# A change to a kernel

A Trainium2 kernel in Tile for eight cores. Each change is traced through the code before it is run; then its result is given, and at the end why.

## The inputs

From the reference program:

~~~python
D_MODEL = 1024
BATCH = 1
SEQ = 1024
DEPTH = 1
D_CONV = D_MODEL // 2
CONV_WIDTH = 31
M_INNER = D_MODEL // 2
M_HEADS = 4
M_HEAD_DIM = M_INNER // M_HEADS
QK_CONV_WIDTH = 4
CHUNK = 64
N_GROUPS = 4
E_PER_GROUP = 8
N_EXPERTS = N_GROUPS * E_PER_GROUP
TOP_K = 2
D_EXPERT = D_MODEL // 2
EXPERT_ROWS = 128
RMS_EPS = 1e-6
LN_EPS = 1e-5
IN_WIDTHS = (D_CONV, D_CONV, M_INNER, M_INNER, M_INNER, M_INNER, M_HEADS, M_HEADS, D_MODEL, D_MODEL)
D_IN = 2 * D_CONV + 4 * M_INNER + 2 * M_HEADS + 2 * D_MODEL
kernel_name = "hybrid_conformer_mlstm_hmoe_adaln"
_drawn_inputs = setup_float32
def setup_float32(seed: int = 0) -> dict:
    key = jax.random.key(0)
    ks = jax.random.split(key, 32)
    L, D = DEPTH, D_MODEL
    def nrm(k, shape, scale):
        return jax.random.normal(k, shape, jnp.float32) * scale
    b_if = jnp.concatenate([
        nrm(ks[6], (L, M_HEADS), 0.1),
        jnp.linspace(3.0, 6.0, M_HEADS, dtype=jnp.float32)[None, :] + nrm(ks[7], (L, M_HEADS), 0.1)], axis=-1)
    return {
        "x": nrm(ks[0], (BATCH, SEQ, D), 1.0),
        "c": nrm(ks[1], (BATCH, D), 1.0),
        "w_ada": nrm(ks[2], (L, D, 6 * D), 0.5 * D ** -0.5),
        "b_ada": nrm(ks[3], (L, 6 * D), 0.02),
        "g_norm1": 1.0 + nrm(ks[4], (L, D), 0.02),
        "w_in": nrm(ks[5], (L, D, D_IN), D ** -0.5),
        "b_if": b_if,
        "conv_dw_w": nrm(ks[8], (L, CONV_WIDTH, D_CONV), CONV_WIDTH ** -0.5),
        "conv_dw_b": nrm(ks[9], (L, D_CONV), 0.02),
        "conv_ln_g": 1.0 + nrm(ks[10], (L, D_CONV), 0.02),
        "conv_ln_b": nrm(ks[11], (L, D_CONV), 0.02),
        "w_conv_out": nrm(ks[12], (L, D_CONV, D), D_CONV ** -0.5),
        "qk_conv_w": nrm(ks[13], (L, QK_CONV_WIDTH, 2 * M_INNER), QK_CONV_WIDTH ** -0.5),
        "qk_conv_b": nrm(ks[14], (L, 2 * M_INNER), 0.02),
        "m_norm_g": 1.0 + nrm(ks[15], (L, M_INNER), 0.02),
        "w_m_out": nrm(ks[16], (L, M_INNER, D), M_INNER ** -0.5),
        "w_out": nrm(ks[17], (L, D, D), D ** -0.5),
        "g_norm2": 1.0 + nrm(ks[18], (L, D), 0.02),
        "w_rg": nrm(ks[19], (L, D, N_GROUPS), D ** -0.5),
        "b_rg": nrm(ks[20], (L, N_GROUPS), 0.01),
        "w_re": nrm(ks[21], (L, D, N_EXPERTS), D ** -0.5),
        "b_re": nrm(ks[22], (L, N_EXPERTS), 0.01),
        "w_e_gate": nrm(ks[23], (L, N_EXPERTS, D, D_EXPERT), D ** -0.5),
        "w_e_up": nrm(ks[24], (L, N_EXPERTS, D, D_EXPERT), D ** -0.5),
        "w_e_down": nrm(ks[25], (L, N_EXPERTS, D_EXPERT, D), D_EXPERT ** -0.5),
        "g_final": 1.0 + nrm(ks[26], (D,), 0.02),
    }
def setup_float32(seed=0):
    import zlib
    import numpy as np
    out = dict(_drawn_inputs(seed))
    spreads = {}
    factors = {'b_ada': 2.913,
     'g_norm1': 8.0,
     'conv_dw_b': 8.0,
     'conv_ln_g': 8.0,
     'conv_ln_b': 8.0,
     'qk_conv_b': 8.0,
     'm_norm_g': 8.0,
     'g_norm2': 5.55,
     'b_rg': 8.0,
     'b_re': 8.0,
     'g_final': 2.8}
    for name, (base, spread) in spreads.items():
        noise = np.random.default_rng([zlib.crc32(name.encode()), seed]).standard_normal(out[name].shape)
        drawn = base * np.exp(spread * noise) if base else spread * noise
        out[name] = __import__('jax').numpy.asarray(drawn.astype(out[name].dtype))
    for name, factor in factors.items():
        out[name] = (out[name] * factor).astype(out[name].dtype)
    return out
def setup_inputs():
    return {k: jnp.asarray(v).astype(jnp.bfloat16) for k, v in setup_float32(0).items()}
~~~

## The kernel

This version passes the check below. Parts that the changes do not touch are left out, as marked.

~~~python
import numpy as np
import concourse.bass as bass
from concourse import mybir
RG = [list(range(8))]
NEG = -1.0e30
def input_shard_spec():
    return {}
def _const_table():
    t = np.zeros((128, 384), np.float32)
    p = np.arange(128)
    t[:, 0:128] = np.eye(128)
    t[:, 128:256] = (p[:, None] <= p[None, :])
# ... lines 13 to 31 left out
def kernel(tc, ins, outs):
    nc = tc.nc
    bf, f32, f16, fr = (mybir.dt.bfloat16, mybir.dt.float32, mybir.dt.float16, mybir.dt.float32r)
    i32, u32 = mybir.dt.int32, mybir.dt.uint32
    AF, OP, AX = mybir.ActivationFunctionType, mybir.AluOpType, mybir.AxisListType
    V, S, G, T = nc.vector, nc.scalar, nc.gpsimd, nc.tensor
    ds = bass.ds
# ... lines 39 to 41 left out
    head = (pid >> 1).with_bounds(min_val=0, max_val=3)
    x, w_in = ins["x"], ins["w_in"]
    def bcast(ap, n):
        return ap.unsqueeze(len(ap.shape)).to_broadcast(list(ap.shape) + [n])
# ... lines 46 to 50 left out
    with (
        tc.sbuf_pool(name="keep", bufs=1) as K,
        tc.psum_pool(name="ps", bufs=8) as PS,
        tc.tile_pool(name="dr", bufs=1, space=bass.MemoryType.DRAM) as DR,
    ):
        def ps(shape, dt, name):
            return PS.tile(shape, dt, name=name, tag="b")
        F_ = tc.sbuf_pool(name="pf", bufs=1, side="right")
        PF = F_.__enter__()
        A = tc.sbuf_pool(name="pa", bufs=1)
        PA = A.__enter__()
        X_ = tc.sbuf_pool(name="px", bufs=1)
        PX = X_.__enter__()
        pidg = nc.gpsimd.partition_id()
        headg = (pidg >> 1).with_bounds(min_val=0, max_val=3)
# ... lines 66 to 68 left out
        def ld(dst, src, eng=None):
            return (eng or nc.sync).dma_start(out=dst, in_=src)
# ... lines 71 to 79 left out
        def ldw(o, n, c0, eng):
            return ld(wr[:, :, o:o + n], w_in[0][:, ds(c0, n)].rearrange("(k p) c -> p k c", p=128), eng)
# ... lines 82 to 90 left out
        for j in range(8):
            xt = PX.tile([128, 1024], bf, name="xt", bufs=7)
            xld.append(ld(xt[:], x[0][128 * j:128 * j + 128, :], nc.sync))
            xts.append(xt)
# ... lines 95 to 118 left out
        ld(bif8[:], ins["b_if"][0:1, :].to_broadcast([128, 8]))
        brt = PA.tile([128, 36], bf, name="brt")
        ld(brt[:, 0:4], ins["b_rg"][0:1, :].to_broadcast([128, 4]))
        ld(brt[:, 4:36], ins["b_re"][0:1, :].to_broadcast([128, 32]))
# ... lines 123 to 127 left out
        wts = []
        def load_expert(pool, e, offs=None):
            out, dmas = [], []
            for q, (nm, key, kt, n) in enumerate((("wg", "w_e_gate", 8, 512), ("wu", "w_e_up", 8, 512), ("wd", "w_e_down", 4, 1024))):
                kw = {} if offs is None else {"offset": offs + 8192 * q}
                t = pool.tile([128, kt, n], bf, name=f"{nm}{e}", **kw)
                src = ins[key][0][ds(pid + 8 * e, 1)].rearrange("o (k p) f -> p (o k) f", p=128)
                for h in range(2):
                    sl = slice(h * kt // 2, (h + 1) * kt // 2)
                    dmas.append(ld(t[:, sl, :], src[:, sl, :]))
                out.append(t)
            wts.append(out)
# ... lines 140 to 147 left out
        ybufs = [DR.tile([1024, 512], bf, name=f"ybuf{h}") for h in range(2)]
        zt = PA.tile([128, 64], bf, name="zt")
        V.memset(zt[:], 0.0)
        for yb in ybufs:
            ld(yb[:].rearrange("(p a) (b f) -> p (a b) f", p=128, f=64), zt[:].unsqueeze(1).to_broadcast([128, 64, 64]))
        idf, tri, stri = ct[:, 0:128], ct[:, 128:256], ct[:, 256:384]
        idb = K.tile([128, 128], bf, name="idb")
        V.tensor_copy(idb[:], idf)
        nhf = K.tile([128, 8], f32, name="nhf")
        V.memset(nhf[:], -0.5)
        def rsq(out, ms, n=1):
            G.tensor_tensor(out, ms, nhf[:, 0:n], op=OP.pow)
        cols = K.tile([128, 128], f32, name="cols")
        prc = ps([128, 8], bf, "prc")
        T.transpose(prc[:], rowsA[0:8, :], idb[0:8, 0:8])
# ... lines 163 to 173 left out
            pm = ps([128, n, 2], f32, "pm" + name)
# ... lines 175 to 187 left out
        T.transpose(pr[:], rowsA[:], idb[0:64, 0:64])
# ... lines 189 to 192 left out
        xT = PX.tile([128, 8, 1024], fr, name="xT")
        def x_tile(j):
            S.activation(junk[:], xts[j][:], AF.Square, accum_out=ss[:, j:j + 1])
            px = ps([128, 8, 128], bf, "px")
            for k in range(8):
                T.transpose(px[:, k, :], xts[j][:, 128 * k:128 * k + 128], idb[:])
            V.tensor_copy(xT[:, :, 128 * j:128 * j + 128], px[:])
        def rstd_half(h):
            c = slice(4 * h, 4 * h + 4)
            i = G.tensor_scalar(rstd[:, c], ss[:, c], 1.0 / 1024, 1e-6, op0=OP.mult, op1=OP.add)
# ... lines 203 to 205 left out
        def rbc_half(h):
            p1 = ps([128, 512], f32, "p1")
            for j4 in range(4):
                j = 4 * h + j4
                T.matmul(p1[:, 128 * j4:128 * j4 + 128], rstd[:, j:j + 1].to_broadcast([128, 128]), idf, start=True, stop=True)
            S.copy(rbc[:, 512 * h:512 * h + 512], p1[:])
# ... lines 212 to 225 left out
        V.tensor_tensor(ifm[:], wr[:, :, 832:840].rearrange("p k (a b) -> p k a b", a=2),
                        pts[:, 4:12].rearrange("p (a b) -> p a b", a=2).unsqueeze(1).to_broadcast([128, 8, 2, 4]), op=OP.mult)
        ifs = PA.tile([128, 8, 2], f32, name="ifs")
        V.tensor_reduce(ifs[:], ifm[:], axis=AX.X, op=OP.add)
# ... lines 230 to 236 left out
        for k in range(8):
            l = sh16[:, k:k + 1].to_broadcast([128, 128])
            T.matmul(pt_[:, 0:448], l, wr[:, k, 384:832], start=k == 0, stop=k == 7)
        for k in range(8):
            l = sh16[:, k:k + 1].to_broadcast([128, 128])
            T.matmul(pt_[:, 448:450], l, ifb[:, k, :], start=k == 0, stop=k == 7)
        S.copy(sht[:, 0:450], pt_[:])
# ... lines 244 to 248 left out
        V.tensor_copy(vt[:, :, 128:130], cst[:].unsqueeze(1).to_broadcast([128, 8, 2]))
        gsend = PA.tile([128, 8, 320], f16, name="gsend")
        ift = PA.tile([128, 8, 4], f32, name="ift")
        def setup_columns():
            prb = ps([128, 64], bf, "prb")
            T.transpose(prb[:], rowsB[:], idb[0:64, 0:64])
# ... lines 255 to 265 left out
            V.tensor_reduce(qkb[:], cols[:, 78:86].rearrange("p (g w) -> p g w", g=2), axis=AX.X, op=OP.add)
# ... lines 267 to 270 left out
            V.tensor_copy(dw2[:].rearrange("p (d c) -> p d c", d=2), dww[0:32, :].unsqueeze(1).to_broadcast([32, 2, 64]))
            T.matmul(pw[:], dw2[:], idb[0:32, 0:32], start=True, stop=True)
# ... lines 273 to 279 left out
            G.tensor_tensor(D[0:64], idf[0:64, 0:64].unsqueeze(1).to_broadcast([64, 16, 64]), bcast(wp[0:64, :], 64), op=OP.mult)
            G.tensor_tensor(D[64:128], idf[64:128, 64:128].unsqueeze(1).to_broadcast([64, 16, 64]), bcast(wp[64:128, :], 64), op=OP.mult)
            dqs = []
            for g in range(2):
                dq = PA.tile([128, 4, 128], f16, name=f"dq{g}")
                G.tensor_tensor(dq[:], idf.unsqueeze(1).to_broadcast([128, 4, 128]), bcast(cols[:, 78 + 4 * g:82 + 4 * g], 128), op=OP.mult)
                dqs.append(dq)
# ... lines 287 to 290 left out
        for j in range(8):
# ... lines 292 to 303 left out
            for k in range(8):
                T.matmul(pz[:], xT[:, k, 128 * j:128 * j + 128], wt[:, k, :], start=k == 0, stop=k == 7)
            zj = PX.tile([128, 452], f32, name="zj", bufs=2)
            V.scalar_tensor_tensor(zj[:], pz[:], rstd[:, j:j + 1], sht[:], op0=OP.mult, op1=OP.add)
            S.activation(gsend[:, j, :], zj[:, 128:448], AF.Tanh, scale=0.5)
            S.copy(vt[:, j, 0:128], zj[:, 0:128])
            G.tensor_copy(ift[:, j, :], zj[:, 448:452])
# ... lines 311 to 313 left out
        for h in range(2):
            hs = slice(512 * h, 512 * h + 512)
            pz = ps([128, 512], f32, "pz")
            for k in range(8):
                T.matmul(pz[:], wc[:, k, 256:384], xT[:, k, hs], start=k == 0, stop=k == 7)
            tz = PX.tile([128, 512], f32, name="tz", bufs=2)
            V.tensor_tensor(tz[:], pz[:], rbc[:, hs], op=OP.mult)
            tb = PX.tile([64, 512], f32, name="tb", bufs=2)
# ... lines 322 to 324 left out
            S.copy(U[64:128, 33 + 512 * h:545 + 512 * h], U[0:64, 32 + 512 * h:544 + 512 * h])
        qk = []
        for g in range(2):
            raw = PA.tile([128, 1032], f16, name=f"raw{g}")
            V.tensor_copy(raw[:, 0:8], nsh[:, g:g + 1].to_broadcast([128, 8]))
            qk.append(raw)
        def qk_half(g, h):
            pz = ps([128, 512], f32, "pz")
            for k in range(8):
                T.matmul(pz[:], wc[:, k, 128 * g:128 * g + 128], xT[:, k, 512 * h:512 * h + 512], start=k == 0, stop=k == 7)
# ... lines 335 to 338 left out
        V.tensor_reduce(bia[:], bsel[:], axis=AX.X, op=OP.add)
# ... lines 340 to 374 left out
        S.copy(csend[:], pcv[:])
        ptm = ps([8, 8], f32, "ptm")
        T.matmul(ptm[:], cm[:, 127:128].to_broadcast([8, 8]), idf[0:8, 0:8], start=True, stop=True)
# ... lines 378 to 380 left out
        sl = PA.tile([8, 8], f32, name="sl")
        V.tensor_scalar(sl[:], tri[0:8, 0:8], -1.0, 1.0, op0=OP.mult, op1=OP.add)
        V.tensor_tensor(tms[:], ptm[:], sl[:], op=OP.mult)
        pmx = PA.tile([8, 1], f32, name="pmx")
        V.tensor_reduce(pmx[:], tms[:], axis=AX.X, op=OP.max)
# ... lines 386 to 395 left out
        S.copy(nmb[:], pnm[:])
# ... lines 397 to 404 left out
        for a in range(2):
            V.tensor_tensor(dgA[:, a, :].rearrange("p (i t) -> p i t", i=4), nmb[:].rearrange("p (i t) -> p i t", i=4),
                            pt[:, 12 + 128 * a:140 + 128 * a].unsqueeze(1).to_broadcast([128, 4, 128]), op=OP.add)
        grcv = K.tile([128, 8, 320], f16, name="grcv")
        exch(grcv[:], gsend[:], "R p S f -> S p R f", "rearrange")
# ... lines 410 to 420 left out
        W_ = tc.sbuf_pool(name="pw", bufs=1, side="right", reuse_waits="tile")
        PW = W_.__enter__()
        Y_ = tc.sbuf_pool(name="py", bufs=1, reuse_waits="tile")
        PY = Y_.__enter__()
        wco = PW.tile([128, 4, 1024], bf, name="wco", offset=0)
        ld(wco[:], ins["w_conv_out"][0].rearrange("(k p) c -> p k c", p=128))
# ... lines 427 to 430 left out
        for s in range(8):
# ... lines 432 to 437 left out
            Es.append(E)
        qT = PA.tile([128, 512], f16, name="qT")
        kT = PA.tile([128, 1024], f16, name="kT")
        for g in range(2):
            dq = dqs[g]
            for h in range(2):
# ... lines 444 to 446 left out
                if g == 1:
                    S.activation(kT[:, 512 * h:512 * h + 512], pq[:], AF.Silu, bias=qkb[:, 1:2])
                else:
                    qs = PY.tile([128, 2, 2, 128], f32, name="qs", bufs=2)
                    S.activation(qs[:].rearrange("p a b c -> p (a b c)"), pq[:], AF.Silu, bias=qkb[:, 0:1])
                    q0 = PY.tile([128, 2, 128], f32, name="q0", bufs=2)
# ... lines 453 to 460 left out
            T.matmul(pS[:, 0:n], kT[:, 128 * s:128 * s + 128], qT[:, 128 * i0:512], start=True, stop=True)
            V.tensor_tensor(P[s][:], pS[:, 0:n], Es[s][:], op=OP.mult)
        hs_ = PY.tile([128, 8, 128], f32, name="hs_")
        pav = [ps([128, 2, 130], f32, "pav") for _ in range(2)]
        for i in range(4):
            for s in range(2 * i + 2):
                o = 128 * (i - s // 2)
                T.matmul(pav[i // 2][:, i % 2, :], P[s][:, o:o + 128], vt[:, s, :], start=s == 0, stop=s == 2 * i + 1)
        den = PY.tile([128, 4], f32, name="den")
        for a in range(2):
            V.tensor_copy(den[:, 2 * a:2 * a + 2], pav[a][:, :, 128])
        V.scalar_tensor_tensor(den[:], den[:], -1.0, den[:], op0=OP.mult, op1=OP.max)
        V.tensor_tensor(den[:], den[:], flo[:], op=OP.max)
        V.reciprocal(den[:], den[:])
        dpar = PY.tile([128, 2, 4], f32, name="dpar")
        for a in range(2):
            V.tensor_scalar(dpar[:, a, :], den[:], pts[:, 2 + a:3 + a], None, op0=OP.mult)
        for i in range(4):
            for a in range(2):
                if a:
                    S.activation(hs_[:, 2 * i + a, :], pav[i // 2][:, i % 2, 0:128], AF.Copy, scale=dpar[:, a, i:i + 1])
                else:
                    V.tensor_scalar(hs_[:, 2 * i + a, :], pav[i // 2][:, i % 2, 0:128], dpar[:, a, i:i + 1], None, op0=OP.mult)
        hrcv = K.tile([128, 8, 128], f32, name="hrcv")
        hwait = exch(hrcv[:], hs_[:], "R p S f -> S p R f", "rearrange")
        wrt = K.tile([128, 8, 36], f32, name="wrt")
        G.tensor_copy(wrt[:], wrt_b[:])
        brf = K.tile([128, 36], f32, name="brf")
        G.tensor_copy(brf[:], brt[:])
        Y_.__exit__(None, None, None)
        A.__exit__(None, None, None)
        K2_ = tc.sbuf_pool(name="keep2", bufs=1, reuse_waits="tile")
        K2 = K2_.__enter__()
        B_ = tc.sbuf_pool(name="pb", bufs=1, reuse_waits="tile")
        PB = B_.__enter__()
        after(load_expert(PW, 1, 40960), hwait)
        W2_ = tc.sbuf_pool(name="pw2", bufs=1, side="right", reuse_waits="tile")
        PW2 = W2_.__enter__()
        after(load_expert(PW2, 2), hwait)
        def row_bc(dst, m):
            for h in range(2):
                pb = ps([128, 512], f32, "pb")
                for k4 in range(4):
                    k = 4 * h + k4
                    T.matmul(pb[:, 128 * k4:128 * k4 + 128], bc[:, m, k:k + 1].to_broadcast([128, 128]), idf, start=True, stop=True)
                (S.copy if h else V.tensor_copy)(dst[:, 512 * h:512 * h + 512], pb[:])
# ... lines 507 to 512 stand in the diff
            V.bn_aggr(out, st[:])
        mv = PB.tile([128, 2], f32, name="mv")
        layer_stats(crcv[:].rearrange("p r c -> p (r c)"), 512, mv[:], "c")
        rs = PB.tile([128, 1], f32, name="rs")
        V.tensor_scalar(rs[:], mv[:, 1:2], 1e-5, None, op0=OP.add)
        rsq(rs[:], rs[:])
        un = PB.tile([128, 512], f32, name="un")
        V.tensor_scalar(un[:], crcv[:].rearrange("p r c -> p (r c)"), mv[:, 0:1], rs[:], op0=OP.subtract, op1=OP.mult)
        pu = ps([128, 4, 128], f32, "pu")
        uT = PB.tile([128, 4, 128], f32, name="uT")
        uh = PB.tile([128, 2, 4, 128], bf, name="uh")
        for k in range(4):
            T.transpose(pu[:, k, :], un[:, 128 * k:128 * k + 128], idf)
        for k in range(4):
# ... lines 527 to 532 stand in the diff
        mh = PB.tile([128, 4, 2], f32, name="mh")
        for h in range(4):
            layer_stats(hm[:, h, :], 128, mh[:, h, :], "h")
        rh = PB.tile([128, 4], f32, name="rh")
        V.tensor_scalar(rh[:], mh[:, :, 1], 1e-5, None, op0=OP.add)
        rsq(rh[:], rh[:], 4)
        for h in range(4):
            V.tensor_scalar(hm[:, h, :], hm[:, h, :], mh[:, h, 0:1], rh[:, h:h + 1], op0=OP.subtract, op1=OP.mult)
        ho = PB.tile([128, 512], f32, name="ho")
        V.scalar_tensor_tensor(ho[:].rearrange("p (r c) -> p r c", r=8), grcv[:, :, 256:320], 1.0,
                               hm[:].rearrange("p h c -> p (h c)").rearrange("p (r c) -> p r c", r=8), op0=OP.add, op1=OP.mult)
        ph = ps([128, 4, 128], f32, "ph")
        hT = PB.tile([128, 2, 4, 128], bf, name="hT")
        for k in range(4):
            T.transpose(ph[:, k, :], ho[:, 128 * k:128 * k + 128], idf)
        mg5 = PB.tile([128, 4], f32, name="mg5")
        V.tensor_scalar(mg5[:], cols[:, 72:76], 0.5, None, op0=OP.mult)
        V.tensor_tensor(hT[:, 0], ph[:], bcast(mg5[:], 128), op=OP.mult)
        for k in range(4):
            V.scalar_tensor_tensor(hT[:, 1, k, :], ph[:, k, :], mg5[:, k:k + 1], hT[:, 0, k, :], op0=OP.mult, op1=OP.subtract)
# ... lines 553 to 571 stand in the diff
            for k in range(4):
                T.transpose(pmT[:, k, :], mg[:, 512 * h + 128 * k:512 * h + 128 * k + 128], idf)
            (S.copy if h else V.tensor_copy)(mT[:, 4 * h:4 * h + 4, :], pmT[:])
        x1 = K2.tile([128, 1024], f32, name="x1")
        s22 = PB.tile([128, 2], f32, name="s22")
        for h in range(2):
            hs = slice(512 * h, 512 * h + 512)
            py = ps([128, 512], f32, "py")
            for k in range(8):
                T.matmul(py[:], mT[:, k, :], wout[:, k, hs], start=k == 0, stop=k == 7)
            V.tensor_tensor(x1[:, hs], py[:], row1[:, hs], op=OP.mult)
            V.tensor_tensor(x1[:, hs], x1[:, hs], xo[:, hs], op=OP.add)
            jk = PB.tile([128, 512], bf, name="jk")
            S.activation(jk[:], x1[:, hs], AF.Square, accum_out=s22[:, h:h + 1])
        s2 = PB.tile([128, 1], f32, name="s2")
        V.tensor_tensor(s2[:], s22[:, 0:1], s22[:, 1:2], op=OP.add)
        V.tensor_scalar(s2[:], s2[:], 1.0 / 1024, 1e-6, op0=OP.mult, op1=OP.add)
        rsq(s2[:], s2[:])
        h2 = PB.tile([128, 1024], f32, name="h2")
        V.tensor_scalar(h2[:, 0:512], x1[:, 0:512], s2[:], None, op0=OP.mult)
        S.activation(h2[:, 512:1024], x1[:, 512:1024], AF.Copy, scale=s2[:])
        h2T = PB.tile([128, 8, 128], f32, name="h2T")
        h2Tb = PB.tile([128, 8, 128], bf, name="h2Tb")
        for h in range(2):
            pmT = ps([128, 4, 128], f32, "pmT")
            for k in range(4):
                T.transpose(pmT[:, k, :], h2[:, 512 * h + 128 * k:512 * h + 128 * k + 128], idf)
            for k4 in range(4):
                k = 4 * h + k4
                if h:
                    S.activation(h2T[:, k, :], pmT[:, k4, :], AF.Identity, scale=bc[:, 1, k:k + 1], bias=bc[:, 2, k:k + 1])
                else:
                    V.tensor_scalar(h2T[:, k, :], pmT[:, k4, :], bc[:, 1, k:k + 1], bc[:, 2, k:k + 1], op0=OP.mult, op1=OP.add)
            G.tensor_copy(h2Tb[:, 4 * h:4 * h + 4, :], h2T[:, 4 * h:4 * h + 4, :])
        ph2 = ps([128, 8, 128], bf, "ph2")
        for k in range(8):
            T.transpose(ph2[:, k, :], h2Tb[:, k, :], idb[:])
        h2b = PB.tile([128, 1024], bf, name="h2b")
        S.copy(h2b[:], ph2[:].rearrange("p k c -> p (k c)"))
        h2all = DR.tile([1024, 1024], bf, name="h2all")
        exch(h2all[:], h2b[:], "R p f -> S (R p) f", "repeat")
        pl = ps([128, 36], f32, "pl")
        for k in range(8):
            T.matmul(pl[:], h2T[:, k, :], wrt[:, k, :], start=k == 0, stop=k == 7)
        lg = PB.tile([128, 36], f32, name="lg")
        V.tensor_tensor(lg[:], pl[:], brf[:], op=OP.add)
        gm = PB.tile([128, 1], f32, name="gm")
        V.tensor_reduce(gm[:], lg[:, 0:4], axis=AX.X, op=OP.max)
        oh = PB.tile([128, 4], f32, name="oh")
        V.tensor_scalar(oh[:], lg[:, 0:4], gm[:], None, op0=OP.is_equal)
        tg = PB.tile([128, 4], f32, name="tg")
        V.tensor_scalar(tg[:], lg[:, 0:4], gm[:], None, op0=OP.subtract)
        S.activation(tg[:], tg[:], AF.Tanh, scale=0.5)
        tq = PB.tile([128, 4], f32, name="tq")
        V.tensor_scalar(tq[:], tg[:], -1.0, 1.0, op0=OP.mult, op1=OP.add)
        V.reciprocal(tq[:], tq[:])
        V.scalar_tensor_tensor(tg[:], tg[:], 1.0, tq[:], op0=OP.add, op1=OP.mult)
        pg = PB.tile([128, 1], f32, name="pg")
        V.tensor_reduce(pg[:], tg[:], axis=AX.X, op=OP.add)
        V.reciprocal(pg[:], pg[:])
        pen = PB.tile([128, 4], f32, name="pen")
        V.tensor_scalar(pen[:], oh[:], -1.0, -NEG, op0=OP.add, op1=OP.mult)
        lm = PB.tile([128, 4, 8], f32, name="lm")
        V.tensor_tensor(lm[:], lg[:, 4:36].rearrange("p (g e) -> p g e", g=4), bcast(oh[:], 8), op=OP.mult)
        V.tensor_tensor(lm[:], lm[:], bcast(pen[:], 8), op=OP.add)
        lmf = lm[:].rearrange("p g e -> p (g e)")
        m8 = PB.tile([128, 8], f32, name="m8")
        V.max(m8[:], lmf)
        dd = PB.tile([128, 2], f32, name="dd")
        V.tensor_tensor(dd[:, 0:1], m8[:, 0:1], m8[:, 1:2], op=OP.subtract)
        V.tensor_scalar(dd[:, 1:2], dd[:, 0:1], -1.0, None, op0=OP.mult)
        S.activation(dd[:], dd[:], AF.Tanh, scale=0.5)
        V.tensor_scalar(dd[:], dd[:], 1.0, 0.5, op0=OP.add, op1=OP.mult)
        V.tensor_scalar(dd[:], dd[:], pg[:], None, op0=OP.mult)
        e1 = PB.tile([128, 32], f32, name="e1")
        e2 = PB.tile([128, 32], f32, name="e2")
        V.tensor_scalar(e1[:], lmf, m8[:, 0:1], dd[:, 0:1], op0=OP.is_equal, op1=OP.mult)
        V.tensor_scalar(e2[:], lmf, m8[:, 1:2], dd[:, 1:2], op0=OP.is_equal, op1=OP.mult)
        rsend = PB.tile([128, 8, 4], f32, name="rsend")
# ... lines 651 to 658 stand in the diff
        M_ = tc.sbuf_pool(name="pm", bufs=1, reuse_waits="tile")
        PC = M_.__enter__()
        iot = PC.tile([128, 640], f16, name="iot")
        G.iota(iot[:], pattern=[[1, 640]], base=0, channel_multiplier=0, allow_small_or_imprecise_dtypes=True)
        base = PC.tile([128, 4], f32, name="base")
        G.iota(base[:], pattern=[[128, 4]], base=1, channel_multiplier=0, allow_small_or_imprecise_dtypes=True)
        ones_b = PC.tile([128, 128], bf, name="ones_b")
        V.memset(ones_b[:], 1.0)
        stri_b = PC.tile([128, 128], bf, name="stri_b")
        V.tensor_copy(stri_b[:], stri)
        tw = PC.tile([128, 8, 9], bf, name="tw")
        G.iota(tw[:, :, 0], pattern=[[1, 8]], base=0, channel_multiplier=0, allow_small_or_imprecise_dtypes=True)
        G.iota(tw[:, :, 1], pattern=[[0, 8]], base=0, channel_multiplier=1, allow_small_or_imprecise_dtypes=True)
        G.memset(tw[:, :, 4], 1.0)
        ind = PC.tile([128, 8, 4], bf, name="ind")
        V.tensor_scalar(ind[:], rw[:], 0.0, None, op0=OP.is_gt)
        prk = ps([128, 9, 4], f32, "prk")
        T.matmul(prk[:, 0:8, :], stri_b[:], ind[:], start=True, stop=False)
        for j in range(7):
            T.matmul(prk[:, j + 1:8, :], ones_b[:], ind[:, j, :].unsqueeze(1).to_broadcast([128, 7 - j, 4]), start=False, stop=j == 6)
        for j in range(8):
            T.matmul(prk[:, 8, :], ones_b[:], ind[:, j, :], start=j == 0, stop=j == 7)
        wtok = PC.tile([128, 8], f32, name="wtok")
        V.tensor_reduce(wtok[:], rw[:], axis=AX.X, op=OP.add)
        V.tensor_copy(tw[:, :, 2], wtok[:])
        V.tensor_tensor(tw[:, :, 3], wtok[:], tw[:, :, 2], op=OP.subtract)
        G.tensor_copy(tw[:, :, 5:9], ind[:])
        rks = PC.tile([128, 9, 4], f32, name="rks")
        V.tensor_copy(rks[:], prk[:])
        rk = rks[:, 0:8, :]
        t0 = PC.tile([128, 8, 4], f32, name="t0")
        t1_ = PC.tile([128, 8, 4], f32, name="t1_")
        isx = PC.tile([128, 8, 4], f32, name="isx")
        slot = PC.tile([128, 8], f32, name="slot")
        slx = PC.tile([128, 8], f32, name="slx")
        V.scalar_tensor_tensor(isx[:], rk, 128.0, ind[:], op0=OP.is_ge, op1=OP.mult)
        V.scalar_tensor_tensor(t0[:], rk, 128.0, ind[:], op0=OP.is_lt, op1=OP.mult)
        V.tensor_tensor(t1_[:], rk, base[:].unsqueeze(1).to_broadcast([128, 8, 4]), op=OP.add)
        V.tensor_tensor(t0[:], t0[:], t1_[:], op=OP.mult)
        V.tensor_reduce(slot[:], t0[:], axis=AX.X, op=OP.add)
        V.tensor_scalar(slot[:], slot[:], -1.0, None, op0=OP.add)
# ... lines 700 to 869 stand in the diff
                        V.tensor_scalar(ys[:], pd[:], wsl[:, e:e + 1], None, op0=OP.mult)
                    i = scatter(ys, h, ius, e)
                    for o in scat[h]:
                        tc.declare_no_dep(i.ins, o.ins, reason="the experts of a core serve disjoint tokens")
                    scat[h].append(i)
                incs.append(cc.remote_dma_broadcast_einops(yrs[h][:], ybufs[h][:].rearrange("(s p) f -> p s f", p=128), remote_sem=cc.sems[h], rearrange="R p S f -> S p R f"))
            for h in range(2):
                cc.wait_inc(cc.sems[h], incs[h], acquire=[yrs[h][:]])
        M_.__exit__(None, None, None)
        D_ = tc.sbuf_pool(name="pd", bufs=1, reuse_waits="tile")
        PC = D_.__enter__()
        x2 = PC.tile([128, 1024], f32, name="x2")
        s33 = PC.tile([128, 2], f32, name="s33")
        for h in range(2):
            hs = slice(512 * h, 512 * h + 512)
            pyr = ps([128, 512], f32, "pyr")
            for r in range(8):
                T.matmul(pyr[:], idb[:], yrs[h][:, r, :], start=r == 0, stop=r == 7)
            V.tensor_tensor(x2[:, hs], pyr[:], gtb[:, 0, hs], op=OP.mult)
            V.tensor_tensor(x2[:, hs], x2[:, hs], x1[:, hs], op=OP.add)
            jk2 = PC.tile([128, 512], bf, name="jk2")
            S.activation(jk2[:], x2[:, hs], AF.Square, accum_out=s33[:, h:h + 1])
        s3 = PC.tile([128, 1], f32, name="s3")
        V.tensor_tensor(s3[:], s33[:, 0:1], s33[:, 1:2], op=OP.add)
        V.tensor_scalar(s3[:], s3[:], 1.0 / 1024, 1e-6, op0=OP.mult, op1=OP.add)
        rsq(s3[:], s3[:])
        ob = PC.tile([128, 1024], bf, name="ob")
        V.scalar_tensor_tensor(ob[:], x2[:], s3[:], gtb[:, 1, :], op0=OP.mult, op1=OP.mult)
        oall = PC.tile([128, 8, 1024], bf, name="oall")
        exch(oall[:], ob[:], "R p f -> S p R f", "repeat")
        ld(outs[0][0].rearrange("(r p) d -> p r d", p=128), oall[:])
        D_.__exit__(None, None, None)
        K2_.__exit__(None, None, None)
        W2_.__exit__(None, None, None)
        W_.__exit__(None, None, None)
        F_.__exit__(None, None, None)
~~~

## The check

Each version is built for the chip and then run in the instruction-level simulator with its race detector on. The run must end, and the outputs must be finite and agree with the reference within bounds. A version can fail by a data race, a semaphore race, a deadlock, NaN or inf, wrong values, a read of memory that it has not written, or a refusal by the build. The simulator fills memory that was never written with NaN and refuses most reads of bytes that still belong to an earlier tile. Tile gives a tile its slot at its first write; tiles of one tag take their slots in the order in which the code first writes them, while other ready work may be reordered; a deadlock over slots is found when the kernel is built.

## Change 1, to the kernel above

~~~diff
--- before.py
+++ after.py
@@ -507,6 +507,8 @@
         gtb = K2.tile([128, 2, 1024], f32, name="gtb")
         row1 = PB.tile([128, 1024], f32, name="row1")
         row_bc(row1[:], 0)
+        row_bc(gtb[:, 0], 3)
+        row_bc(gtb[:, 1], 4)
         def layer_stats(src, n, out, name):
             st = PB.tile([128, 6], f32, name="bn" + name, bufs=2)
             V.bn_stats(st[:], src)
@@ -527,6 +529,16 @@
             S.activation(uT[:, k, :], pu[:, k, :], AF.Silu, scale=cols[:, 64 + k:65 + k], bias=cols[:, 68 + k:69 + k])
         V.tensor_copy(uh[:, 0], uT[:])
         V.tensor_tensor(uh[:, 1], uT[:], uh[:, 0], op=OP.subtract)
+        t1s = []
+        for h in range(2):
+            hs = slice(512 * h, 512 * h + 512)
+            pya = ps([128, 512], f32, "pya")
+            for k in range(8):
+                T.matmul(pya[:], uh[:, k // 4, k % 4, :], wco[:, k % 4, hs], start=k == 0, stop=k == 7)
+            t1 = PB.tile([128, 512], f32, name="t1", bufs=2)
+            V.scalar_tensor_tensor(t1[:].rearrange("p (r c) -> p r c", r=2), grcv[:, 2 * h:2 * h + 2, 0:256], 1.0,
+                                   pya[:].rearrange("p (r c) -> p r c", r=2), op0=OP.add, op1=OP.mult)
+            t1s.append(t1)
         hm = PB.tile([128, 4, 128], f32, name="hm")
         hv = hrcv[:].rearrange("p (h a) c -> p h a c", a=2)
         V.tensor_tensor(hm[:], hv[:, :, 0, :], hv[:, :, 1, :], op=OP.add)
@@ -553,19 +565,13 @@
         mg = PB.tile([128, 1024], f32, name="mg")
         for h in range(2):
             hs = slice(512 * h, 512 * h + 512)
-            pya = ps([128, 512], f32, "pya")
-            for k in range(8):
-                T.matmul(pya[:], uh[:, k // 4, k % 4, :], wco[:, k % 4, hs], start=k == 0, stop=k == 7)
-            t1 = PB.tile([128, 512], f32, name="t1", bufs=2)
-            V.scalar_tensor_tensor(t1[:].rearrange("p (r c) -> p r c", r=2), grcv[:, 2 * h:2 * h + 2, 0:256], 1.0,
-                                   pya[:].rearrange("p (r c) -> p r c", r=2), op0=OP.add, op1=OP.mult)
             pyb = ps([128, 512], f32, "pyb")
             for k in range(8):
                 T.matmul(pyb[:], hT[:, k // 4, k % 4, :], wmo[:, k % 4, hs], start=k == 0, stop=k == 7)
             t2 = PB.tile([128, 512], f32, name="t2", bufs=2)
             V.scalar_tensor_tensor(t2[:].rearrange("p (r c) -> p r c", r=2), grcv[:, 4 + 2 * h:6 + 2 * h, 0:256], 1.0,
                                    pyb[:].rearrange("p (r c) -> p r c", r=2), op0=OP.add, op1=OP.mult)
-            G.tensor_tensor(mg[:, hs], t1[:], t2[:], op=OP.add)
+            G.tensor_tensor(mg[:, hs], t1s[h][:], t2[:], op=OP.add)
         mT = PB.tile([128, 8, 128], fr, name="mT")
         for h in range(2):
             pmT = ps([128, 4, 128], f32, "pmT")
@@ -651,8 +657,6 @@
         V.tensor_tensor(rsend[:].rearrange("p s e -> p e s"), e1[:].rearrange("p (e s) -> p e s", e=4), e2[:].rearrange("p (e s) -> p e s", e=4), op=OP.add)
         rw = K2.tile([128, 8, 4], f32, name="rw")
         wi = exch(rw[:], rsend[:], "R p S f -> S p R f", "rearrange")
-        row_bc(gtb[:, 0], 3)
-        row_bc(gtb[:, 1], 4)
         w3 = load_expert(PF, 3, 0)
         after(w3[2:], wi)
         B_.__exit__(None, None, None)
@@ -700,170 +704,138 @@
         oh = PC.tile([128, 8, 512], bf, name="oh")
         for j in range(8):
             V.tensor_scalar(oh[:, j, :], iot[:, 0:512], slot[:, j:j + 1], None, op0=OP.is_equal)
+        def index(p_, n, iug, ius, wsl, name, bufs=1):
+            sl = PC.tile([128, n, 9], f32, name="sl" + name, bufs=bufs)
+            V.tensor_copy(sl[:], p_)
+            ix = PC.tile([128, n], f32, name="ix" + name, bufs=bufs)
+            V.scalar_tensor_tensor(ix[:], sl[:, :, 0], 128.0, sl[:, :, 1], op0=OP.mult, op1=OP.add)
+            V.tensor_copy(iug[:], ix[:])
+            V.tensor_scalar(ix[:], ix[:], 2048.0, None, op0=OP.add)
+            V.scalar_tensor_tensor(ix[:], sl[:, :, 4], -2048.0, ix[:], op0=OP.mult, op1=OP.add)
+            V.tensor_copy(ius[:], ix[:])
+            V.tensor_tensor(wsl[:], sl[:, :, 2], sl[:, :, 3], op=OP.add)
+            return sl
+        def fetch(iug, c, name, bufs=1):
+            xg = PC.tile([128, 1024], bf, name=name, bufs=bufs)
+            G.indirect_dma_start(out=xg[:], out_offset=None, in_=h2all[:], in_offset=bass.IndirectOffsetOnAxis(ap=iug[:, c:c + 1], axis=0))
+            return xg
+        def scatter(ys, h, ius, c):
+            return G.indirect_dma_start(out=ybufs[h][:], out_offset=bass.IndirectOffsetOnAxis(ap=ius[:, c:c + 1], axis=0),
+                                        in_=ys[:], in_offset=None, bounds_check=1023, oob_is_err=False)
+        def turn(xg, name, eng, bufs=1):
+            pxg = ps([128, 8, 128], bf, "pxg")
+            for k in range(8):
+                T.transpose(pxg[:, k, :], xg[:, 128 * k:128 * k + 128], idb[:])
+            xT = PC.tile([128, 8, 128], bf, name=name, bufs=bufs)
+            eng(xT[:], pxg[:])
+            return xT
+        def gate_up(e, xT, mask, name, bufs=1):
+            wg, wu, wd = wts[e]
+            pg_ = ps([128, 512], f32, "pg_")
+            pu_ = ps([128, 512], f32, "pu_")
+            for (w, p_) in ((wg, pg_), (wu, pu_)):
+                for k in range(8):
+                    T.matmul(p_[:], xT[:, k, :], w[:, k, :], start=k == 0, stop=k == 7)
+            sg = PC.tile([128, 512], f32, name="sg" + name, bufs=bufs)
+            S.activation(sg[:], pg_[:], AF.Silu)
+            hb = PC.tile([128, 512], bf, name="hb" + name, bufs=bufs)
+            if mask is None:
+                V.tensor_tensor(hb[:], sg[:], pu_[:], op=OP.mult)
+            else:
+                V.scalar_tensor_tensor(hb[:], sg[:], mask, pu_[:], op0=OP.mult, op1=OP.mult)
+            return hb
+        def turn_h(hb, hT, eng):
+            phb = ps([128, 4, 128], bf, "phb")
+            for f in range(4):
+                T.transpose(phb[:, f, :], hb[:, 128 * f:128 * f + 128], idb[:])
+            eng(hT, phb[:])
+        iug = PC.tile([128, 4], u32, name="iug")
+        ius = PC.tile([128, 4], u32, name="ius")
+        wsl = PC.tile([128, 4], f32, name="wsl")
+        pi = ps([128, 4, 9], f32, "pi")
+        for e in range(4):
+            for j in range(8):
+                T.matmul(pi[:, e, :], oh[:, j, 128 * e:128 * e + 128], tw[:, j, :], start=j == 0, stop=j == 7)
+        index(pi[:], 4, iug, ius, wsl, "m")
+        xgs = [fetch(iug, e, "xg", 4) for e in range(4)]
         ov = PC.tile([128, 5], f32, name="ov")
         V.memset(ov[:, 0:1], 0.0)
         V.tensor_scalar(ov[:, 1:5], rks[:, 8, :], -128.0, 0.0, op0=OP.add, op1=OP.max)
-        cn = PC.tile([1, 8], f32, name="cn")
-        V.tensor_scalar(cn[:, 0:4], ov[0:1, 1:5], 0.0, None, op0=OP.is_gt)
+        cni = PC.tile([1, 8], i32, name="cni")
+        V.tensor_copy(cni[:, 0:4], ov[0:1, 1:5])
         for e in range(1, 4):
             V.tensor_tensor(ov[:, e + 1:e + 2], ov[:, e + 1:e + 2], ov[:, e:e + 1], op=OP.add)
-        V.tensor_scalar(cn[:, 4:5], ov[0:1, 4:5], 0.0, None, op0=OP.is_gt)
-        for e in range(3, -1, -1):
-            V.scalar_tensor_tensor(cn[:, e:e + 1], cn[:, e + 1:e + 2], 2.0, cn[:, e:e + 1], op0=OP.mult, op1=OP.add)
-        V.tensor_copy(cn[:, 1:2], ov[0:1, 4:5])
-        cni = PC.tile([1, 2], i32, name="cni")
-        V.tensor_copy(cni[:], cn[:, 0:2])
+        V.tensor_copy(cni[:, 4:5], ov[0:1, 4:5])
         ovb = PC.tile([128, 4], f32, name="ovb")
         V.tensor_scalar(ovb[:], ov[:, 0:4], -127.0, None, op0=OP.add)
         V.tensor_tensor(t1_[:], rk, ovb[:].unsqueeze(1).to_broadcast([128, 8, 4]), op=OP.add)
         V.tensor_tensor(isx[:], isx[:], t1_[:], op=OP.mult)
         V.tensor_reduce(slx[:], isx[:], axis=AX.X, op=OP.add)
         V.tensor_scalar(slx[:], slx[:], -1.0, None, op0=OP.add)
-        ohx = PC.tile([128, 8, 128], bf, name="ohx")
-        slx2 = PC.tile([128, 8], f32, name="slx2")
-        V.tensor_copy(slx2[:], slx[:])
-        RM = [T.shape_register(e) for e in range(4)]
-        RO = [T.shape_register(4 + e) for e in range(4)]
-        RD = T.shape_register(8)
-        def index(p_, n, iug, ius, wsl, c):
-            sl = PC.tile([128, 4, 9], f32, name="sl", bufs=2)
-            V.tensor_copy(sl[:, 0:n, :], p_)
-            ix = PC.tile([128, 4], f32, name="ix", bufs=2)
-            V.scalar_tensor_tensor(ix[:, 0:n], sl[:, 0:n, 0], 128.0, sl[:, 0:n, 1], op0=OP.mult, op1=OP.add)
-            V.tensor_copy(iug[:, c:c + n], ix[:, 0:n])
-            V.tensor_tensor(wsl[:, c:c + n], sl[:, 0:n, 2], sl[:, 0:n, 3], op=OP.add)
-            V.tensor_scalar(ix[:, 0:n], ix[:, 0:n], 2048.0, None, op0=OP.add)
-            V.scalar_tensor_tensor(ix[:, 0:n], sl[:, 0:n, 4], -2048.0, ix[:, 0:n], op0=OP.mult, op1=OP.add)
-            V.tensor_copy(ius[:, c:c + n], ix[:, 0:n])
-            return sl
-        def fetch(iug, c, name, bufs):
-            xg = PC.tile([128, 1024], bf, name=name, bufs=bufs)
-            G.indirect_dma_start(out=xg[:], out_offset=None, in_=h2all[:], in_offset=bass.IndirectOffsetOnAxis(ap=iug[:, c:c + 1], axis=0))
-            return xg
-        def turn(xg, dst, eng):
-            pxg = ps([128, 8, 128], bf, "pxg")
-            for k in range(8):
-                T.transpose(pxg[:, k, :], xg[:, 128 * k:128 * k + 128], idb[:])
-            eng(dst, pxg[:])
-        def masks(sl, name):
-            mk = PC.tile([128, 4], bf, name="mk" + name)
-            V.tensor_copy(mk[:], sl[:, 0, 5:9])
-            pk = ps([128, 4, 128], f32, "pk")
+        def xindex(sx, name):
+            ohx = PC.tile([128, 8, 128], bf, name="ohx" + name)
+            for j in range(8):
+                V.tensor_scalar(ohx[:, j, :], iot[:, 0:128], sx[:, j:j + 1], None, op0=OP.is_equal)
+            pix = ps([128, 1, 9], f32, "pi")
+            for j in range(8):
+                T.matmul(pix[:, 0, :], ohx[:, j, :], tw[:, j, :], start=j == 0, stop=j == 7)
+            t = (PC.tile([128, 1], u32, name="ug" + name), PC.tile([128, 1], u32, name="us" + name), PC.tile([128, 1], f32, name="ws" + name))
+            sl = index(pix[:], 1, t[0], t[1], t[2], "x" + name)
+            return t, sl, fetch(t[0], 0, "xgx" + name)
+        def xblock(t, sl, xg, name, cnts):
+            xT = turn(xg, "xTx" + name, V.tensor_copy)
+            ya = PC.tile([128, 1024], f32, name="ya" + name)
+            V.memset(ya[:], 0.0)
+            def one(e):
+                hb = gate_up(e, xT, sl[:, 0, 5 + e:6 + e], "x")
+                hT = PC.tile([128, 4, 128], bf, name="hTx")
+                turn_h(hb, hT[:], V.tensor_copy)
+                for h in range(2):
+                    hs = slice(512 * h, 512 * h + 512)
+                    pd = ps([128, 512], f32, "pd")
+                    for f in range(4):
+                        T.matmul(pd[:], hT[:, f, :], wts[e][2][:, f, hs], start=f == 0, stop=f == 3)
+                    V.scalar_tensor_tensor(ya[:, hs], pd[:], t[2][:], ya[:, hs], op0=OP.mult, op1=OP.add)
             for e in range(4):
-                T.matmul(pk[:, e, :], mk[:, e:e + 1].to_broadcast([128, 128]), idb[:], start=True, stop=True)
-            mrow = PC.tile([128, 4, 128], bf, name="mrow" + name)
-            V.tensor_copy(mrow[:], pk[:])
-            return mrow
-        def scatter(ys, h, ius, c):
-            return G.indirect_dma_start(out=ybufs[h][:], out_offset=bass.IndirectOffsetOnAxis(ap=ius[:, c:c + 1], axis=0),
-                                        in_=ys[:], in_offset=None, bounds_check=1023, oob_is_err=False)
-        nov = nc.values_load(cni[0:1, 1:2], min_val=0, max_val=1024)
-        with tc.If(nov > 128):
-            with tc.For_i(128, nov, 128):
-                V.tensor_scalar(slx2[:], slx2[:], -128.0, None, op0=OP.add)
-                for j in range(8):
-                    V.tensor_scalar(ohx[:, j, :], iot[:, 0:128], slx2[:, j:j + 1], None, op0=OP.is_equal)
-                pi = ps([128, 1, 9], f32, "pi")
-                for j in range(8):
-                    T.matmul(pi[:, 0, :], ohx[:, j, :], tw[:, j, :], start=j == 0, stop=j == 7)
-                fug = PC.tile([128, 1], u32, name="fug")
-                fus = PC.tile([128, 1], u32, name="fus")
-                fws = PC.tile([128, 1], f32, name="fws")
-                mrow = masks(index(pi[:], 1, fug, fus, fws, 0), "f")
-                xg = fetch(fug, 0, "xg", 5)
-                fT = PC.tile([128, 8, 128], bf, name="fT")
-                turn(xg, fT[:], V.tensor_copy)
-                fh = PC.tile([128, 4, 4, 128], bf, name="fh")
-                for e in range(4):
-                    wg, wu, wd = wts[e]
-                    pg_ = ps([128, 4, 128], f32, "pg_")
-                    pu_ = ps([128, 4, 128], f32, "pu_")
-                    for (w, p_) in ((wg, pg_), (wu, pu_)):
-                        for f in range(4):
-                            for k in range(8):
-                                T.matmul(p_[:, f, :], w[:, k, 128 * f:128 * f + 128], fT[:, k, :], start=k == 0, stop=k == 7)
-                    sg = PC.tile([128, 2, 256], f32, name="sg", bufs=2)
-                    sgv = sg[:].rearrange("p a (b c) -> p (a b) c", b=2)
-                    S.activation(sgv, pg_[:], AF.Silu)
-                    V.tensor_tensor(sgv, sgv, pu_[:], op=OP.mult)
-                    V.tensor_tensor(fh[:, e], sgv, mrow[:, e, :].unsqueeze(1).to_broadcast([128, 4, 128]), op=OP.mult)
-                for h in range(2):
-                    pd = ps([128, 512], f32, "pd")
-                    for q in range(16):
-                        T.matmul(pd[:], fh[:, q // 4, q % 4, :], wts[q // 4][2][:, q % 4, 512 * h:512 * h + 512], start=q == 0, stop=q == 15)
-                    ys = PC.tile([128, 512], bf, name="ys", bufs=5)
-                    V.tensor_scalar(ys[:], pd[:], fws[:], None, op0=OP.mult)
-                    scatter(ys, h, fus, 0)
-        iug = PC.tile([128, 5], u32, name="iug")
-        ius = PC.tile([128, 5], u32, name="ius")
-        wsl = PC.tile([128, 5], f32, name="wsl")
-        pi = ps([128, 4, 9], f32, "pi")
+                if cnts is None:
+                    one(e)
+                else:
+                    with tc.If(cnts[e] > 0):
+                        one(e)
+            for h in range(2):
+                ys = PC.tile([128, 512], bf, name="ysx", bufs=2)
+                S.copy(ys[:], ya[:, 512 * h:512 * h + 512])
+                scatter(ys, h, t[1], 0)
+        first = xindex(slx, "m")
+        cnts = [nc.values_load(cni[0:1, e:e + 1], min_val=0, max_val=1024) for e in range(4)]
+        nov = nc.values_load(cni[0:1, 4:5], min_val=0, max_val=1024)
+        hall = PC.tile([128, 4, 4, 128], bf, name="oh")
+        xTs, hbs = [], []
+        xTs.append(turn(xgs[0], "xT", V.tensor_copy, 2))
         for e in range(4):
-            for j in range(8):
-                T.matmul(pi[:, e, :], oh[:, j, 128 * e:128 * e + 128], tw[:, j, :], start=j == 0, stop=j == 7)
-        index(pi[:], 4, iug, ius, wsl, 0)
-        xgs = [fetch(iug, 0, "xg", 5)]
-        ohm = PC.tile([128, 8, 128], bf, name="ohm")
-        for j in range(8):
-            V.tensor_scalar(ohm[:, j, :], iot[:, 0:128], slx[:, j:j + 1], None, op0=OP.is_equal)
-        pix = ps([128, 1, 9], f32, "pi")
-        for j in range(8):
-            last = T.matmul(pix[:, 0, :], ohm[:, j, :], tw[:, j, :], start=j == 0, stop=j == 7)
-        slq = index(pix[:], 1, iug, ius, wsl, 4)
-        xgx = fetch(iug, 4, "xg", 5)
-        for e in range(1, 4):
-            xgs.append(fetch(iug, e, "xg", 5))
-        mrow = masks(slq, "m")
-        word = nc.values_load(cni[0:1, 0:1], engines=[mybir.EngineType.PE], min_val=0, max_val=31)
-        for e in range(4):
-            n_e = ((word >> e) & 1) + 1
-            T.move_shape([RM[e], RO[e]], [[(1, 128), (128 * (4 - e), n_e)], [(1, 128), (128, n_e)]])
-        T.move_shape([RD], [[(1, ((word >> 4) & 1) * 510 + 2)]])
-        xT5 = PC.tile([128, 8, 5, 128], bf, name="xT5")
-        turn(xgs[0], xT5[:, :, 0, :], V.tensor_copy)
-        turn(xgx, xT5[:, :, 4, :], S.copy)
-        turn(xgs[1], xT5[:, :, 1, :], V.tensor_copy)
-        hbs = []
-        hball = PC.tile([128, 4, 4, 2, 128], bf, name="oh")
-        for e in range(4):
-            wg, wu, wd = wts[e]
-            hb = hball[:, e]
-            for f2 in range(2):
-                pg_ = ps([128, 2, 2, 128], f32, "pg_")
-                pu_ = ps([128, 2, 2, 128], f32, "pu_")
-                for (w, p_) in ((wg, pg_), (wu, pu_)):
-                    for f in range(2):
-                        fo = 128 * (2 * f2 + f)
-                        for k in range(8):
-                            o_, m_ = p_[:, f], xT5[:, k, e:5:4 - e, :]
-                            if k:
-                                o_, m_ = o_.shape_from_register(RO[e]), m_.shape_from_register(RM[e])
-                            T.matmul(o_, w[:, k, fo:fo + 128], m_, start=k == 0, stop=k == 7)
-                sg = PC.tile([128, 2, 256], f32, name="sg", bufs=2)
-                S.activation(sg[:], pg_[:].rearrange("p a b c -> p a (b c)"), AF.Silu)
-                V.tensor_tensor(hb[:, 2 * f2:2 * f2 + 2].rearrange("p a b c -> p a (b c)"), sg[:], pu_[:].rearrange("p a b c -> p a (b c)"), op=OP.mult)
-            G.tensor_tensor(hb[:, :, 1, :], hb[:, :, 1, :], mrow[:, e, :].unsqueeze(1).to_broadcast([128, 4, 128]), op=OP.mult)
-            hbs.append(hb)
-            if e < 2:
-                turn(xgs[e + 2], xT5[:, :, e + 2, :], V.tensor_copy)
+            if e < 3:
+                xTs.append(turn(xgs[e + 1], "xT", S.copy if e == 0 else V.tensor_copy, 2))
+            hbs.append(gate_up(e, xTs[e], None, "", 2))
+            if e:
+                turn_h(hbs[e - 1], hall[:, e - 1], V.tensor_copy)
+        with tc.If(nov > 0):
+            xblock(*first, "m", cnts)
+            with tc.If(nov > 128):
+                with tc.For_i(128, nov, 128):
+                    V.tensor_scalar(slx[:], slx[:], -128.0, None, op0=OP.add)
+                    xblock(*xindex(slx, "m"), "m", None)
+        turn_h(hbs[3], hall[:, 3], V.tensor_copy)
         yrs = [PW.tile([128, 8, 512], bf, name=f"yr{h}", offset=8192 * h) for h in range(2)]
         scat = [[], []]
         with tc.collective(replica_groups=RG, shared_outs=[yrs[0][:], yrs[1][:]], sems=2) as cc:
             incs = []
             for h in range(2):
                 hs = slice(512 * h, 512 * h + 512)
-                for e in range(5):
-                    ys = PC.tile([128, 512], bf, name="ys", bufs=5)
+                for e in range(4):
+                    ys = PC.tile([128, 512], bf, name="ys", bufs=4)
                     pd = ps([128, 512], f32, "pd")
-                    if e < 4:
-                        for f in range(4):
-                            T.matmul(pd[:], hbs[e][:, f, 0, :], wts[e][2][:, f, hs], start=f == 0, stop=f == 3)
-                    else:
-                        for q in range(16):
-                            o_, m_ = pd[:], wts[q // 4][2][:, q % 4, hs]
-                            if q:
-                                o_, m_ = o_.shape_from_register(RD), m_.shape_from_register(RD)
-                            T.matmul(o_, hbs[q // 4][:, q % 4, 1, :], m_, start=q == 0, stop=q == 15)
+                    for f in range(4):
+                        T.matmul(pd[:], hall[:, e, f, :], wts[e][2][:, f, hs], start=f == 0, stop=f == 3)
                     if e % 2:
                         S.activation(ys[:], pd[:], AF.Copy, scale=wsl[:, e:e + 1])
                     else:
~~~

### Trace

1. The diff, in order.
 - Hunk 1: `row_bc(gtb[:, 0], 3)` and `row_bc(gtb[:, 1], 4)` move up. They touch `gtb` (K2), `bc` and four "pb" tiles of PSUM tag "b".
 - Hunk 2: the `pya` matmuls and `t1` are hoisted before `hm`, into list `t1s`.
 - Hunk 3: the merge loop reads `t1s[h]`.
 - Hunk 4: removes the old `row_bc` calls.
 - Hunk 5: the shape-register overflow path becomes four dense experts plus `xblock` under `tc.If`. New tags: "hb", "xT", "xTxm", "yam", "sgx", "hbx", "hTx", "ysx", and "oh" shared by `oh` and `hall`.

2. Hunks 1 and 4: is `bc[:, 3]` or `bc[:, 4]` written before the earlier read? The code between the old and new positions is printed or in the diff, and none of it writes `bc`, so both positions see the same `bc`. `gtb` is declared just above. Its readers come in the last pool, after both positions. Each `pb` is [128, 512] f32, 2048 bytes, one bank, and is freed by one copy.

3. Hunks 2 and 3: `t1` has bufs=2. h=0 takes one slot and h=1 the other; both live until `G.tensor_tensor(mg[:, hs], t1s[h][:], t2[:], ...)`. No third `t1` exists, so no slot wait arises. `uh[:, 0]` and `uh[:, 1]` are both written just above the matmuls. The operands `wco[:, k % 4, hs]` and `grcv[:, 2 * h:2 * h + 2, 0:256]` are unchanged. `grcv` was sent from `gsend`, which is complete long before, so an earlier wait on V cannot hold back its own sender. The Pool add reads two SBUF tiles and no PSUM, which is legal.

4. Slot arithmetic. `rks[:, 8, :]` holds the counts. `ov[:, 1:5]` is max(count-128, 0), and `cni[:, 0:4]` takes it before the prefix loop. After the loop `ov[:, 4]` is the total, copied to `cni[:, 4:5]`. Columns 5 to 7 of `cni` are never written; are they read? The loads use `cni[0:1, e:e + 1]` for e=0..3 and `cni[0:1, 4:5]` only, so no. An overflow token gets rk + prefix - 127, then `slx` adds -1: rk - 128 + prefix, starting at 0. Other tokens get -1, which matches no `iot` value.

5. `index` for the main block: `sl` is [128, 4, 9] from `pi`. `ix` = 128*j + p goes to `iug`; then +2048 and -2048*valid goes to `ius`. An empty slot gives gather row 0 and scatter row 2048, above `bounds_check=1023` with `oob_is_err=False`, so it is dropped. For n=1 the outputs are [128, 1] and `sl[:, :, 0]` is [128, 1]; the shapes agree.

6. Main pipeline by hand, two slots each for "xT" and "hb".
 - Before e=0, xT0 is written. At e=0: xT1, then hb0.
 - e=1: xT2 needs xT0's slot, whose last reader is gate_up(0), already issued. hb1 takes the second slot; `turn_h` reads hb0 into `hall[:, 0]`.
 - e=2: xT3 follows gate_up(1). hb2 needs hb0's slot, freed by the turn at e=1.
 - e=3: hb3 needs hb1's slot, freed at e=2; hb2 is turned. hb3 is turned after the If.
 Every slot is waited on only by code behind its last reader.

7. "oh" slot: `oh` is 8*512*2 = 8192 bytes, `hall` 4096. The first write to `hall` is at e=1; the last read of `oh` is the last `pi` matmul, before e=0. No tile cycle. All four `hall` sections are written before the down matmuls.

8. Matmul shapes: `p_` [128, 512] f32 fills one bank; stationary `xT[:, k, :]` is [d, tokens], moving `w[:, k, :]` has 512 columns. The result is tokens by hidden. Transposes put hidden on partitions in `phb` (bf, matching its input), and `hall[:, e, f, :]` against `wd[:, f, hs]` gives tokens by 512. `V.tensor_tensor(hb[:], sg[:], pu_[:], ...)` has one PSUM input, within the rule that the Trainium skill's page "PSUM — Partial Sum Buffer" gives for VectorE. `pi` runs its four groups one after another, so one group's `start` cannot cut an open group in the bank.

9. Overflow block: the mask `sl[:, 0, 5 + e:6 + e]` is a [128, 1] f32 scalar and zeroes rows of other experts. `ya` is memset before any `If(cnts[e] > 0)`, so a skipped expert leaves written zeros. In later blocks `cnts is None` and all four experts run. With nov=200, the first block covers slots 0..127, and the loop from 128 runs once with `slx` shifted by -128, covering 128..199. With nov=0 nothing is scattered, as wanted.

10. Tags reused in the loop: `xindex(slx, "m")` inside `For_i` takes "ohxm", "ugm", "usm", "wsm", "slxm", "ixxm", "xgxm" again, with bufs=1. Can a new tile wait on an old one that is still needed? The old `usm` is last read by `scatter` at the end of the first `xblock`; the old `slxm` and `wsm` by `one(3)`; the old `xgxm` by the turn at its start. All stand before `tc.If(nov > 128)`, and nothing reads `first` afterwards. In code order there is no cycle. These tiles were first written outside the If, however, and the printed lines do not show at which nesting level their release is placed. This is a residual risk of a build deadlock, not a finding.

11. DRAM order: overflow scatters write `ybufs[h]` before the main scatters. `declare_no_dep` pairs only entries of `scat[h]`, so the edges to overflow scatters and to the zero fill remain. Rows are disjoint in any case, since a token has at most one expert on a core: its two experts share a group, and the core holds one expert per group. The broadcast reads `ybufs[h]` after all of them.

12. Space: the removed large tiles and slots (xT5 10 KiB, fh 4, fT 2, one xg 2, ohm 2, mrow 2, one ys 1) come to 23 KiB. The new ones (xT 4, xTx 2, ya 4, hb 2, sgx 2, hbx 1, hTx 1, ysx 2, xgx 2) come to 20 KiB. There is no growth.

13. Weighing: the values, shapes, slots and DRAM order close. The riskiest new access is the loop's reuse of the single-slot "m" tags under nested Ifs; code order closes it, because `xblock(*first, "m", cnts)` ends before `with tc.If(nov > 128):`. The forecast is a pass, with a slot deadlock at build as the main alternative.

Verdict before the run: it passes the check (chance of passing: 70 in 100).

### Result

The version deadlocked.

~~~text
concourse.bass_interp.DeadlockException: Deadlock detected!
Tile slxm_2009 (needed by I-1974, BassTileConditionalBlock from kernel.py::823) is waiting for a slot of tag 'slxm' (without tag= or offset=, a tile's tag is its name) of pool 'pm' (bufs=1); all of that tag's slots are held by slxm_1548.
If the tiles on a line above must be live at the same time, raise bufs= for their tag or give some of them another tag.
Core 0 deadlocked waiting for tile slot slxm_2009 (space=SB, bytes=8192, tag=Some("slxm_pm_1391")) in instruction I-1974
~~~

## Trying a fix

Tile `slxm_2009` wants the tag's only slot, which `slxm_1548` holds. The tag is `"sl" + name` with name "xm". `first = xindex(slx, "m")` writes 1548 before `with tc.If(nov > 0):`, and the masks in that block read it. The repeated `xindex(slx, "m")` in the loop writes 2009. Line 823, counted by the diff, is `with tc.If(nov > 128):`. An If is one unit outside it, so 1548 is likely released only after the outer If, which must first finish the nested block that needs 2009. Step 10 lets code order free the slot. The change's repeated call sets this off. `usm`, `wsm` and `xgxm` also cross the If boundary and need the same cure. A second slot each keeps the early gather; moving `first` inside would lose it.

~~~diff
--- before.py
+++ after.py
@@ -780,7 +780,7 @@
             for j in range(8):
                 T.matmul(pix[:, 0, :], ohx[:, j, :], tw[:, j, :], start=j == 0, stop=j == 7)
-            t = (PC.tile([128, 1], u32, name="ug" + name), PC.tile([128, 1], u32, name="us" + name), PC.tile([128, 1], f32, name="ws" + name))
-            sl = index(pix[:], 1, t[0], t[1], t[2], "x" + name)
-            return t, sl, fetch(t[0], 0, "xgx" + name)
+            t = (PC.tile([128, 1], u32, name="ug" + name), PC.tile([128, 1], u32, name="us" + name, bufs=2), PC.tile([128, 1], f32, name="ws" + name, bufs=2))
+            sl = index(pix[:], 1, t[0], t[1], t[2], "x" + name, 2)
+            return t, sl, fetch(t[0], 0, "xgx" + name, 2)
         def xblock(t, sl, xg, name, cnts):
             xT = turn(xg, "xTx" + name, V.tensor_copy)
~~~

With two slots, the first block keeps one for the whole outer If and the loop reuses the other. `ohxm` and `ugm` are last read before the If; `xTxm` and `yam` live wholly inside it, so one slot suffices. The patch adds 2 KiB for `xgxm` and under 256 bytes per partition besides. The pool's large tiles rise from 46 to 48 KiB, against 49 before the change. A fault in the nested Ifs that the deadlock hid is the main risk; a pass is likelier. Chance of passing: 77 in 100.

The patched version passed the check.

The pass confirms that the second slots remove the deadlock; the patched version was not run on a chip. The patch cures the fault for the check and keeps the early index and gather, as well as the nested Ifs. It gives up about 2 KiB of space. No run tested the second slots of `usm`, `wsm` and `xgxm` alone. `ixxm` got one as well, though its last reader stands before the If. Moving `first = xindex(slx, "m")` inside `with tc.If(nov > 0):`, the other place that the try names, was not run.

## Why change 1 failed

Tile schedules an If as one discrete unit, and releases a tile only after all its accessors. So a tile written before the outermost If and read inside it keeps its slot until that If has ended, and a later tile of its tag first written inside needs another slot. Before the change no tile written before the If and read in it had such a successor: `slx2` was rewritten in place.

On a chip. The build stops while the instructions are being ordered, so no program exists and nothing reaches a chip.

The trace in hindsight. Step 10 went wrong. It found the reused tags and named the last reader of the old `slxm`, yet closed on "All stand before `tc.If(nov > 128)`" and "In code order there is no cycle". It called the release level unseen and the deadlock "a residual risk", but the placement of `first = xindex(slx, "m")` before `with tc.If(nov > 0):`, with the If as one unit for the scheduler, was enough to decide. Step 13 repeated the mistake by comparing with the inner If only. Step 1's list of new tags leaves out `slxm`, `usm`, `wsm` and `xgxm`, the ones that matter here, and counts "oh" among the new tags although `oh` and `hball` already shared it. The space sums of step 12 recount correctly, and steps 6 and 7 hold.

To carry over. When a helper that creates single-slot tiles is called once before a `tc.If` and again inside it, check each tag: if the first tile is still read inside that outer If and a new tile of the tag is first written there, the block waits on itself. Count the whole outermost If that begins after the first tile's write as one step, not its inner lines.
